# A change to a kernel

A Trainium2 kernel in raw Bass. Each change is traced through the code before it is run; then its result is given, and at the end why.

## The inputs

From the reference program:

~~~python
D_MODEL = 1024
BATCH = 1
SEQ = 512
DEPTH = 2
N_META = 16
CHUNK = 128
EPS = 1e-6
SSD_HEADS = 16
SSD_HEAD_DIM = 64
SSD_INNER = SSD_HEADS * SSD_HEAD_DIM
SSD_GROUPS = 4
SSD_STATE = 128
SSD_CONV = 4
SSD_XBC = SSD_INNER + 2 * SSD_GROUPS * SSD_STATE
RET_HEADS = 4
RET_QK_DIM = 256
RET_V_DIM = 256
RET_QK_WIDTH = RET_HEADS * RET_QK_DIM
RET_WIDTH = RET_HEADS * RET_V_DIM
SB_HEADS = 16
SB_HEAD_DIM = 64
SB_WIDTH = SB_HEADS * SB_HEAD_DIM
LRU_WIDTH = 1024
LRU_BLOCKS = 8
LRU_BLOCK = LRU_WIDTH // LRU_BLOCKS
LRU_CONV = 4
LRU_C = 8.0
FFN_DIM = 2816
FFN_CONV = 3
MIX0_IN = SSD_INNER + SSD_XBC + SSD_HEADS + 2 * RET_QK_WIDTH + 2 * RET_WIDTH
MIX0_OUT = SSD_INNER + RET_WIDTH
MIX1_IN = 3 * SB_WIDTH + 2 * LRU_WIDTH
MIX1_OUT = SB_WIDTH + LRU_WIDTH
kernel_name = 'hybrid_ssd_retention_stickbreak_rglru_block'
~~~

The reference program's inputs, by name, type and shape:

~~~text
x: float32 [1, 512, 1024]
meta_tokens: float32 [16, 1024]
l0_mix_norm: float32 [1024]
l0_w_in: float32 [1024, 7184]
l0_ssd_conv_w: float32 [4, 2048]
l0_ssd_conv_b: float32 [2048]
l0_ssd_dt_bias: float32 [16]
l0_ssd_a_log: float32 [16]
l0_ssd_d: float32 [16]
l0_ssd_norm: float32 [1024]
l0_ret_norm: float32 [1024]
l0_w_out: float32 [2048, 1024]
l0_ffn_norm: float32 [1024]
l0_ffn_w_in: float32 [1024, 5632]
l0_ffn_conv_w: float32 [3, 5632]
l0_ffn_conv_b: float32 [5632]
l0_ffn_w_out: float32 [2816, 1024]
l1_mix_norm: float32 [1024]
l1_w_in: float32 [1024, 5120]
l1_lru_conv_w: float32 [4, 1024]
l1_lru_conv_b: float32 [1024]
l1_lru_wa: float32 [8, 128, 128]
l1_lru_ba: float32 [1024]
l1_lru_wx: float32 [8, 128, 128]
l1_lru_bx: float32 [1024]
l1_lru_lambda: float32 [1024]
l1_w_out: float32 [2048, 1024]
l1_ffn_norm: float32 [1024]
l1_ffn_w_in: float32 [1024, 5632]
l1_ffn_conv_w: float32 [3, 5632]
l1_ffn_conv_b: float32 [5632]
l1_ffn_w_out: float32 [2816, 1024]
final_norm: float32 [1024]
~~~

## The kernel

This version passes the check below. Parts that the changes do not touch are left out, as marked.

~~~python
import concourse.bass as bass
from concourse import mybir
from contextlib import ExitStack
P = 128
D_MODEL, SEQ, N_META = 1024, 512, 16
T = SEQ + N_META
H2 = T // 2
FROM_MIX1, FROM_CONV1, FROM_OUT = 12, 14, N_META
KD = D_MODEL // P
EPS = 1e-6
SSD_HEADS, SSD_GROUPS, HEAD = 16, 4, 64
HPG = SSD_HEADS // SSD_GROUPS
RET_HEADS = 4
SB_SCALE = HEAD ** -0.5
# ... lines 15 to 19 left out
NT = 5
# ... lines 21 to 23 left out
CAUSAL = sum(WJ)
# ... lines 25 to 27 left out
BANKS = [(0, 512, 0), (1, 416, 512), (2, 416, 928)]
RET_PIECES = [(0, 0, 288, 0, 0, 0), (0, 288, 240, 1, 0, 288), (1, 128, 400, 2, 0, 528),
              (2, 256, 272, 1, 240, 928), (3, 384, 144, 0, 288, 1200), (4, 512, 16, 0, 432, 1344)]
SSD_OUT = (((0, 256, 0), (256, 272, 3)), ((0, 256, 1), (256, 272, 2)))
# ... lines 32 to 55 stand in the diff
                  ("ssd_cw", 64), ("ssd_cb", 16), ("ssd_norm", 8), ("ret_norm", 8),
                  ("f0_cw", 3 * 2 * KF), ("f0_cb", 2 * KF), ("f1_cw", 3 * 2 * KF), ("f1_cb", 2 * KF),
                  ("lru_cw", 32), ("lru_cb", 8), ("lru_ba", 8), ("lru_bx", 8), ("lru_lam", 8),
                  ("ssd_d", 16), ("ssd_dtb", 1), ("ssd_alog", 1)]:
# ... lines 60 to 67 left out
DT_ROWS, DT_GROUPS, DT_AT = 32, 4, 264
TQ = T // DT_GROUPS
EARLY = (tuple(range(8)), (0, 1, 2, 3, 8, 9, 10, 11))
LATE = tuple(tuple(k for k in range(16) if k not in e) for e in EARLY)
H_TILES = (slice(0, 1), slice(1, 2), slice(2, 4), slice(4, 6), slice(6, 8))
H_FIRST = {t.start: c for c, t in enumerate(H_TILES)}
ZEROS_AHEAD = 22
LAST_HALVES = (slice(N_META, N_META + 256), slice(N_META + 256, T))
OUT_RUNS = ((slice(0, 2), slice(2, 4), slice(4, 6), slice(6, 8)),
            (slice(0, 2), slice(2, 4), slice(4, 6), slice(6, 7), slice(7, 8)))
PIECE_BREAK = {0: 256, FROM_MIX1: 272}
# ... lines 79 to 88 left out
class Chain:
    def __init__(self, eng, sem):
        self.eng, self.sem, self.base, self.n = eng, sem, 0, 0
    def link(self, ins):
        ins.then_inc(self.sem, 1)
        self.n += 1
        self.eng.wait_ge(self.sem, self.base + self.n)
# ... lines 96 to 101 left out
def build(nc, x_h, vec_h, cst_h, dec_h, w_dt, w_ssd, w_ret, w_out0, w_fi0, w_fo0, w_l1, w_out1, w_fi1, w_fo1,
# ... lines 103 to 106 left out
    with ctx:
        def sb(name, shape, dt=f32, where=ctx):
            return where.enter_context(nc.sbuf_tensor(name, shape, dt))
# ... lines 110 to 121 left out
        late_eye = sb("late_eye", [P, P])
        ident, ones = cst[:, 0:P], cst[:, P:2 * P]
# ... lines 124 to 133 left out
        with scope() as mix:
            yT = sb("yT", [P, 16, T], f32, mix)
# ... lines 136 to 169 left out
                rq_lo = sb("rq_lo", [P, 2, T], f32r, s2)
                v_hi, v_lo = (sb(n, [P, LONG, 256], f32r, s2) for n in ("v_hi", "v_lo"))
                sdec_hi, sdec_lo = (sb(n, [P, OFF[LONG]], f32r, s2) for n in ("sdec_hi", "sdec_lo"))
# ... lines 173 to 179 stand in the diff
                sv_tok = [sb(f"sv_tok{s}", [P, NT, P], f32, s3) for s in range(2)]
                lbuf = sb("lbuf", [P, CAUSAL], f32, s3)
                reach = sb("reach", [P, CAUSAL], f32, s3)
                wts = [sb(f"wts{s}", [P, WTS], f32, s3) for s in range(2)]
                lt, lb = (sb(n, [P, T], f32, s3) for n in ("lt", "lb"))
# ... lines 185 to 196 left out
        sp_ = ctx.enter_context(nc.psum_tensor("small", [P, 4, 512], f32))
# ... lines 198 to 201 left out
        def pieces_of(t0):
            if T - t0 == 512:
                return [(0, t0, 512, 0)]
            at = PIECE_BREAK[t0]
            return [(0, t0, at - t0, 512 - (at - t0)), (1, at, T - at, 0)]
        def gout(s, t0=0):
            return flat(gp[s][:])[:, pieces_of(t0)[0][3]:pieces_of(t0)[0][3] + T - t0]
        sp_flat = flat(sp_[:])
        def pcol(name, c=0, n=1, rows=P):
            return vec[0:rows, bass.ds(COLS[name] + c, n)]
        cs_d = nc.dram_tensor("cs_scratch", [SSD_HEADS, T], f32, kind="Internal").ap()
# ... lines 213 to 220 left out
        v_seq, a_seq = sem("v_seq"), sem("a_seq")
# ... lines 222 to 249 left out
        z_done, l_done, reach_done, keys_done, wb_done, w_done, pv_done = (
            sem(n) for n in ("z_done", "l_done", "reach_done", "keys_done", "wb_done", "w_done", "pv_done"))
        lm_done, tvs_done, svmain_done, svtok_done, ysb_done, gu_done, gth_done, ylru_done = (
            sem(n) for n in ("lm_done", "tvs_done", "svmain_done", "svtok_done", "ysb_done", "gu_done", "gth_done", "ylru_done"))
        turned_in = sem("turned_in")
        prep_done, spl_done, spl_ln, zero_done = sem("prep_done"), sem("spl_done"), sem("spl_ln"), sem("zero_done")
        def send(eng, h, run):
            tiles, toks = OUT_RUNS[h][run], LAST_HALVES[h]
            eng.wait_ge(final_done, h * len(OUT_RUNS[0]) + run + 1)
            eng.dma_start(out[:, tiles, toks.start - N_META:toks.stop - N_META], yT[:, tiles, toks]).then_inc(out_done, 16)
        block = ctx.enter_context(nc.Block())
        @block.sync
        def _(sp):
            def unit(w, src, kt=KD):
                wait_count(sp, lo_done, w.v - 1)
                sp.dma_start(raw[w.par][:, 0:kt * P], src).then_inc(raw_in[w.par], 16)
            for c, tiles in enumerate(H_TILES):
                sp.dma_start(hT[:, tiles, :], x_h[:, tiles, :]).then_inc(h_in[c], 16)
# ... lines 268 to 280 left out
            def stream(base, n, src, kt=KD):
                with sp.Fori(0, n // 2) as i:
                    for s in range(2):
                        unit(At(2, i, base + s), src[2 * i + s], kt)
# ... lines 285 to 287 left out
            def turn_heads(i, b):
                if isinstance(i, int) and i == 0:
                    sp.wait_ge(zero_done, 1)
                for c, src, dst in ((0, qs[b % 2], q_turned), (1, ks[b % 2], k_turned)):
                    if isinstance(i, int):
                        t = At(10, i, T_L1 + 5 * b + c)
# ... lines 294 to 300 stand in the diff
                        if c == 4:
                            if isinstance(i, int):
                                sp.wait_ge(unit_done, W_L1)
# ... lines 304 to 330 left out
        def _(pe):
            def gemm(w, t, rhs_hi, rhs_lo, k0=0, kt=KD, first=True, last=True, ready=None, after=None, t0=0,
                     freed=None, psum=None, width=P):
                psum = gp[t.par] if psum is None else psum
                pe.wait_ge(lo_done, w.v + 1)
                if first:
                    wait_count(pe, pair_free[t.par], t.half)
                for k in range(kt):
                    if ready is not None:
                        pe.wait_ge(ready[0], ready[1] + k0 + k + 1)
                    cols = slice(k * P, k * P + width)
                    for n, (wp, rp) in enumerate(((whi, rhs_hi), (whi, rhs_lo), (wlo, rhs_hi))):
                        for h, q0, n_cols, c0 in pieces_of(t0):
                            ins = pe.matmul(psum[:, h, c0:c0 + n_cols], wp[w.par][:, cols], rp[:, k0 + k, q0:q0 + n_cols],
                                            start=first and k == 0 and n == 0,
# ... lines 346 to 348 left out
                    elif freed is not None:
                        ins.then_inc(freed, 1)
                    if after is not None:
# ... lines 352 to 361 left out
            def to_tokens(src, bank0, done):
                for i in range(NT):
                    for c in range(2):
                        ins = pe.transpose(sp_[0:SZ[i], bank0 + i // 2, (i % 2) * 256 + c * P:(i % 2) * 256 + (c + 1) * P],
                                           src[:, c, P * i:P * i + SZ[i]], ident)
                ins.then_inc(done, 1)
            def causal(keys, queries, done):
                for j, q0, n, b, c0, _ in PIECES:
                    ins = pe.matmul(sp_[0:SZ[j], b, c0:c0 + n], keys[:, P * j:P * j + SZ[j]], queries[:, q0:q0 + n],
                                    start=True, stop=True)
                ins.then_inc(done, 1)
            def ret_scores(r):
                pe.wait_ge(rlo_done, 2 * (r + 1))
                for j, q0, n, b, c0, _ in RET_PIECES:
                    for d in range(2):
                        for p, (kk, qq) in enumerate(((rk_hi, rq_hi), (rk_hi, rq_lo), (rk_lo, rq_hi))):
                            ins = pe.matmul(sp_[0:SZ[j], b, c0:c0 + n], kk[:, d, P * j:P * j + SZ[j]],
                                            qq[:, d, q0:q0 + n], start=d == 0 and p == 0, stop=d == 1 and p == 2)
                ins.then_inc(sc_done, 1)
            def zeros_ahead(n):
                pe.wait_ge(zeros_done, 1)
                for _ in range(n):
                    pe.matmul(sp_[:, 0, 0:448], eyes[:, 0:P], eyes[:], start=True, stop=True)
            def dt_products():
                pe.wait_ge(dtw_done, 1)
                for k in range(KD):
                    for g in range(DT_GROUPS):
                        ins = pe.matmul(sp_[DT_ROWS * g:DT_ROWS * (g + 1), 1, DT_AT:DT_AT + TQ], dtw[:, k, :],
                                        hT[:, k, TQ * g:TQ * (g + 1)], start=k == 0, stop=k == KD - 1,
                                        skip_group_check=True)
# ... lines 392 to 396 left out
            def dt_turned(k):
                if k == 2:
                    pe.wait_ge(cs_done, 1)
                    pe.wait_ge(third_done, 1)
                    for n, src in enumerate((dtx, csr)):
                        for i in range(NT):
                            ins = pe.transpose(sp_[0:SZ[i], 2, 80 * n + 16 * i:80 * n + 16 * i + 16],
                                               src[:, P * i:P * i + SZ[i]], ident[0:16, 0:16])
# ... lines 405 to 423 left out
            def ssd_values(g, c):
                pe.wait_ge(m_done, HPG * g + 2 * c + 2)
                for j in range(NT):
                    for q0, n, b in SSD_OUT[c]:
                        at, skip = max(q0, P * j), max(P * j - q0, 0)
                        if skip >= n:
                            continue
                        for e in range(2):
                            rows = slice(HEAD * e, HEAD * (e + 1))
                            ins = pe.matmul(sp_[rows, b, skip:n], x_dt[0:SZ[j], j, P * c + HEAD * e:P * c + HEAD * (e + 1)],
                                            dec[2 * c + e][0:SZ[j], OFF[j] + at - P * j:OFF[j] + q0 + n - P * j],
                                            start=j == 0, stop=P * (j + 1) >= min(q0 + n, T), skip_group_check=True)
# ... lines 436 to 451 left out
            def ret_values(c):
                for j in range(NT):
                    for q0, n, b in MIXED[c]:
                        at, skip = max(q0, P * j), max(P * j - q0, 0)
                        if skip >= n:
                            continue
                        cols, ch_ = slice(OFF[j] + at - P * j, OFF[j] + q0 + n - P * j), slice(c * P, (c + 1) * P)
# ... lines 459 to 461 left out
                        for p, (vv, ss) in enumerate(passes):
                            ins = pe.matmul(sp_[:, b, skip:n], vv[0:SZ[j], j, ch_], ss[0:SZ[j], cols],
                                            start=j == 0 and p == 0,
                                            stop=p == len(passes) - 1 and P * (j + 1) >= min(q0 + n, T),
                                            skip_group_check=True)
# ... lines 467 to 501 left out
            def project(wb, tb, rhs_hi, rhs_lo, kt, ready, per=2, t0=0, whole=True):
                def tile(i, s, first_pair):
                    for kh in range(per):
                        gemm(At(2 * per, i, wb + per * s + kh), At(2, i, tb + s), rhs_hi, rhs_lo, k0=kh * kt, kt=kt,
                             first=kh == 0, last=kh == per - 1, ready=ready if first_pair and s == 0 else None,
# ... lines 507 to 517 left out
                          after=norm_behind(n) if s == 0 else None, t0=t0)
                with pe.Fori(1, KF) as i:
                    for s in range(2):
                        hgemm(At(2, i, wb + s), At(2, i, tb + s), t0=t0)
            project(W_OUT0 + KD, T_OUT0 + KD, y_hi, y_lo, KD, (ylo_done, KD), per=1)
            ffn_in(W_FI0, T_FI0, 1)
            project(W_FO0, T_FO0, hid_hi, hid_lo, KH, (hlo_done, 0))
# ... lines 525 to 537 stand in the diff
                    ins = pe.matmul(sp_[:, bk, c0:c0 + w], never[:], eyes[:, e0:e0 + w], start=False, stop=True,
                                    skip_group_check=True)
                ins.then_inc(z_done, 1)
            def to_keys(n, e):
                head = 2 * n + e
# ... lines 543 to 562 stand in the diff
            def values_first(n, b):
# ... lines 564 to 570 stand in the diff
                    q0 = max(N_META, P * j)
                    for e in range(2):
                        c = head_rows(e)
                        ins = pe.matmul(sp_[c, 3, q0 - N_META:512], sv_tok[b][:, j, c],
                                        wts[e][:, SB_OFF[j]:SB_OFF[j] + T - q0], start=j == 0,
                                        stop=j == NT - 1, skip_group_check=True)
                ins.then_inc(pv_done, 1)
            def gates(n, b, half_n):
                wait_count(pe, w_done, n)
                pe.wait_ge(xc_done, n + 1)
                pe.wait_ge(gw_in[b], 16 * (half_n + 1))
                for gate, pieces in enumerate(GATE_PIECES):
                    for t0, w, bk, c0 in pieces:
                        ins = pe.matmul(sp_[:, bk, c0:c0 + w], gw[b][:, gate * P:(gate + 1) * P], xc[:, t0:t0 + w],
                                        start=True, stop=True, skip_group_check=True)
                ins.then_inc(gates_done, 1)
            def v_out(n):
                wait_count(pe, ysb_done, n - 1)
                for i in range(4):
                    pe.transpose(sp_[:, 3, P * i:P * (i + 1)], vs[:, P * i:P * (i + 1)], ident)
                for e, (bk, c0) in enumerate(V_LAST):
                    ins = pe.matmul(sp_[0:N_META, bk, c0:c0 + HEAD], vs[:, SEQ:T], ident[:, HEAD * e:HEAD * (e + 1)],
                                    start=True, stop=True)
                ins.then_inc(tvs_done, 1)
            def l1_small(i, b, unit, k):
                n = 2 * i + b
                before = not (isinstance(n, int) and n == 0)
                if (unit, k) == (0, 3) and before:
                    to_keys(n - 1, 1)
                if (unit, k) == (1, 2):
                    gates(n, b, i)
                if (unit, k) == (1, 5):
                    pe.wait_ge(tri_done, n + 1)
                    v_out(n)
                    scores(n, b, 0, (lambda: values_first(n - 1, 1 - b)) if before else None)
                    if before:
                        pe.wait_ge(svmain_done, n + 1)
                        values(n - 1, 1 - b)
                if (unit, k) == (3, 2):
                    to_keys(n, 0)
                if (unit, k) == (3, 4):
                    scores(n, b, 1)
# ... lines 613 to 629 left out
            for c in range(KD):
                def after(k):
# ... lines 632 to 635 left out
                    if c == 7 and k == 0:
                        values_first(7, 1)
# ... lines 638 to 643 left out
            def last_sums(h, src, start, stop):
                for i in range(2):
                    at = LAST_HALVES[h].start + P * i
                    ins = pe.matmul(sp_[:, 2 * h, i:i + 1], src[:, at:at + P], ones[:, 0:1], start=start and i == 0,
                                    stop=stop, skip_group_check=True)
                return ins
            def last_spread(h):
                pe.wait_ge(finv_done, h + 1)
                for i in range(2):
                    ins = pe.matmul(sp_[:, 2 * h + 1, P * i:P * (i + 1)],
                                    frs[:, 2 * h + i:2 * h + i + 1].to_broadcast([P, P]), ident, start=True, stop=True)
                ins.then_inc(fbc_done, 1)
            def last_tile(h, after):
                t = At(0, 0, T_FO1 + KD - 1)
                wait_count(pe, pair_free[t.par], t.half)
                for k in range(KF):
# ... lines 660 to 662 left out
                    cols = slice(k % KH * P, (k % KH + 1) * P)
                    for n, (wp, rp) in enumerate(((whi, hid_hi), (whi, hid_lo), (wlo, hid_hi))):
# ... lines 665 to 684 left out
        def _(act):
            ch = Chain(act, a_seq)
            def split_hi(w, kt=KD):
                act.wait_ge(raw_in[w.par], 16 * (w.half + 1))
                wait_count(act, unit_done, w.v - 1)
                act.activation(whi[w.par][:, 0:kt * P], raw[w.par][:, 0:kt * P], ACT.Copy).then_inc(hi_done, 1)
                act.wait_ge(hi_done, w.v + 1)
            def gained(n, m):
                act.activation(hn_hi[:, m, :], hT[:, m, :], ACT.Copy, scale=pcol(NORMS[n], m)).then_inc(nhi_done, 1)
# ... lines 694 to 717 left out
            for n, dst in enumerate(squares):
# ... lines 719 to 723 left out
            act.activation(aexp[:], pcol("ssd_alog", rows=16), ACT.Exp).then_inc(aexp_done, 1)
            ch.link(act.activation(nspt[:], pcol("lru_lam", 0, 8), ACT.Abs))
            act.wait_ge(dtx_done, 1)
            ch.link(act.activation(dtl, dtx, ACT.Abs))
            act.activation(nspt[:], nspt[:], ACT.Exp, scale=-1.0)
            ch.link(act.activation(dtl, dtl, ACT.Exp, scale=-1.0))
# ... lines 730 to 732 left out
            def load_bc(g):
                src = cs_d[bass.ds(HPG * g, HPG), :].unsqueeze(0).to_broadcast([P, HPG, T])
                act.dma_start(cs_bc[:], src).then_inc(bc_in, 16)
# ... lines 736 to 744 left out
            def ssd_small(g, step):
# ... lines 746 to 751 left out
                if step == 2:
# ... lines 753 to 755 left out
                    act.activation(cbs[0:SZ[4], FULL:CAUSAL], sp_[0:SZ[4], 2, 416:432], ACT.Copy).then_inc(cbs_done, 1)
# ... lines 757 to 784 left out
            def ssd_stage(g):
                for c in range(6):
                    back = c == 0 and not (isinstance(g, int) and g < 2)
# ... lines 788 to 807 left out
            def ret_small(r, step):
                if step == 2:
                    act.wait_ge(vtok_done, r + 1)
                    act.activation(v_hi[:], v_tok[:, 0:LONG, :], ACT.Copy).then_inc(vhi_done, 1)
                if step == 3:
                    act.wait_ge(sdec_done, r + 1)
                    act.activation(sdec_hi[:], sdec[:, 0:OFF[LONG]], ACT.Copy).then_inc(sdhi_done, 1)
                if step == 5:
# ... lines 816 to 818 left out
                    for c in range(2):
                        act.wait_ge(o_done, 2 * r + c + 1)
                        for q0, n, b in MIXED[c]:
                            ins = act.activation(osq[:, c, q0:q0 + n], sp_[:, b, 0:n], ACT.Square)
# ... lines 823 to 831 left out
            for c in range(8):
                back = {0: SSD_GROUPS - 2, 6: SSD_GROUPS - 1}
                if c == 0:
                    ssd_small(SSD_GROUPS - 1, 0)
                if c in back:
                    ssd_small(back[c], 6)
                split_hi(At(8, 0, W_RET + c + 1))
                if c in back:
                    ssd_small(back[c], 7)
# ... lines 841 to 848 left out
            def rotated_hi(dst, count):
                act.wait_ge(rot_done, count)
                act.activation(dst[:], rot[:], ACT.Copy).then_inc(rhi_done, 1)
# ... lines 852 to 867 left out
            def y_early(L, wb):
                for k, y in enumerate(EARLY[L]):
# ... lines 870 to 873 left out
                    act.activation(hn_hi[:, k, :], yT[:, y, :], ACT.Copy).then_inc(yhi_done, 1)
                split_hi(At(0, 0, wb + 1))
            def y_late(L, tiles):
                for k in tiles:
                    act.activation(y_hi[:, k, :], yT[:, LATE[L][k], :], ACT.Copy).then_inc(yhi_done, 1)
# ... lines 879 to 886 left out
            def project(wb, tb, kt, n, per=2, following=True):
                def tile(i, s, m, last=False):
# ... lines 889 to 901 left out
                    else:
                        act.wait_ge(sq_done, KD * n + m + 1)
                        act.activation(hT[:, m, N_META:T], hT[:, m, N_META:T], ACT.Copy,
# ... lines 905 to 912 left out
            def ffn_in(wb, tb, L):
                n = slice(FROM_CONV1 * L, T)
# ... lines 915 to 917 left out
                def hid(i):
                    act.wait_ge(hidf_done, KF * L + i)
                    act.activation(hid_hi[:, i - 1, n], hidf[:, n], ACT.Copy).then_inc(hhi_done, 1)
# ... lines 921 to 940 left out
            project(W_FO0, T_FO0, KH, 2)
            split_hi(At(10, 0, W_L1 + 1))
            inverse_root(2)
# ... lines 944 to 955 stand in the diff
            def load_exp():
                act.activation(idle_a[:, 0:1], eps_col[:], ACT.Exp)
            def load_log_exp():
# ... lines 959 to 961 left out
            def weigh(n, e):
                wait_count(act, pv_done, n)
                late = wts[e][0:N_META, SB_OFF[1]:SB_OFF[1] + NT * WTS_STEP].rearrange("p (j c) -> p j c", c=WTS_STEP)
                for k, tiles in enumerate(SB_BANKS):
# ... lines 966 to 978 stand in the diff
                for gate, dst in enumerate((tr, ti)):
                    for t0, w, bk, c0 in GATE_PIECES[gate]:
                        ins = act.activation(dst[:, t0:t0 + w], sp_[:, bk, c0:c0 + w], ACT.Tanh, scale=0.5,
# ... lines 982 to 989 left out
            def l1_v(n, b):
                act.wait_ge(tvs_done, n + 1)
                wait_count(act, pv_done, n - 1)
                act.activation(sv_tok[b][:, 0:4, :], sp_[:, 3, :].rearrange("p (i c) -> p i c", c=P),
                               ACT.Copy).then_inc(svmain_done, 1)
            def l1_v_last(n, b):
                for e, (bk, c0) in enumerate(V_LAST):
                    ins = act.activation(sv_tok[b][0:N_META, 4, HEAD * e:HEAD * (e + 1)],
# ... lines 998 to 1004 stand in the diff
            def hb_col(gate, n):
                return hb[:, gate, bass.ds(n, 1)]
            def nsp_col(n):
                return nsp[:, bass.ds(n, 1)]
            for c in range(1, 5):
# ... lines 1010 to 1014 left out
            def l1_block(i, b, out=0, following=6, turn=None):
# ... lines 1016 to 1018 left out
                before = not (isinstance(n, int) and n == 0)
                if before:
                    weigh(n - 1, 1)
                else:
                    split(1)
                split(2)
                l1_gates(n)
                l1_v(n, b)
                def between():
                    l1_v_last(n, b)
                    if before:
                        l1_first_out(n - 1)
                    else:
                        split(3)
                def behind():
                    if before:
                        split(3)
                        l1_heads_out(n - 1)
                load_log_exp()
                soft(n, 0, between, behind)
                weigh(n, 0)
                split(4)
                def last():
                    split(5)
                    if turn is not None:
# ... lines 1044 to 1058 left out
            act.wait_ge(pv_done, 8)
            l1_first_out(7)
# ... lines 1061 to 1073 left out
            for h, toks in enumerate(LAST_HALVES):
# ... lines 1075 to 1077 left out
                act.activation(hT[:, KD - 1, toks], hT[:, KD - 1, toks], ACT.Copy,
# ... lines 1079 to 1085 left out
        def _(ve):
            ch = Chain(ve, v_seq)
            def split_lo(w, kt=KD):
                ve.wait_ge(hi_done, w.v + 1)
                n = slice(0, kt * P)
# ... lines 1091 to 1097 left out
            def add_squares(n, m, s, first=False):
                ve.wait_ge(sq_done, KD * n + m + 1)
                if first:
# ... lines 1101 to 1107 left out
            def evacuate(w, t, dst, scale=None, t0=0):
                ve.wait_ge(unit_done, w.v + 1)
                if scale is None:
# ... lines 1111 to 1114 left out
            def conv(dst, src, taps, w0, b0, link, done, t0=0):
                dst = dst[:, t0:T] if t0 else dst
                link(ve.tensor_scalar(dst, src[:, t0 + taps - 1:taps - 1 + T], w0(taps - 1), b0, ALU.mult, ALU.add))
                for k in range(taps - 2, -1, -1):
                    ins = ve.scalar_tensor_tensor(dst, src[:, t0 + k:k + T], w0(k), dst, ALU.mult, ALU.add)
                    if k:
                        link(ins)
                ins.then_inc(done, 1)
            ve.memset(eyes[:], 0.0).then_inc(zeros_done, 1)
            for src in conv_in:
                ve.memset(src[:, 0:3], 0.0)
# ... lines 1126 to 1138 left out
            for n, src in enumerate(squares):
                ve.wait_ge(sq_done, 2 * n + 4)
                ch.link(ve.tensor_tensor(sums, sums, src, ALU.add))
# ... lines 1142 to 1145 left out
            def dt_in():
                ve.wait_ge(dtp_done, 1)
                for g in range(DT_GROUPS):
                    rows, cols = slice(DT_ROWS * g, DT_ROWS * g + SSD_HEADS), slice(TQ * g, TQ * (g + 1))
                    ins = ve.tensor_tensor(dtx[:, cols], sp_[rows, 1, DT_AT:DT_AT + TQ], rstd[rows, cols], ALU.mult)
                ins.then_inc(dtx0_done, 1)
                ve.wait_ge(dtx0_done, 1)
                ve.tensor_scalar(dtx, dtx, pcol("ssd_dtb", rows=16), None, ALU.add).then_inc(dtx_done, 1)
            def dt_sums():
                ve.wait_ge(dtl_done, 1)
                ch.link(ve.scalar_tensor_tensor(dtx, dtx, 0.0, dtl, ALU.max, ALU.add))
                ve.wait_ge(aexp_done, 1)
                ch.link(ve.tensor_scalar(dtl, dtx, aexp[:, 0:1], -1.0, ALU.mult, ALU.mult))
# ... lines 1159 to 1166 left out
            def ssd_conv(g, c):
# ... lines 1168 to 1174 left out
                conv(xcv[:, c, :], ub[:, c % 2, :], 4, lambda k: pcol("ssd_cw", 4 * ct + k), pcol("ssd_cb", ct),
                     ch.link, conv_done)
            def bc4(ap, n):
                return ap.unsqueeze(3).to_broadcast([n, ap.shape[1], HPG, HEAD])
# ... lines 1179 to 1261 left out
            for e in range(2):
                rows = slice(HEAD * e, HEAD * (e + 1))
# ... lines 1264 to 1351 left out
            def ret_small(r, step):
# ... lines 1353 to 1382 left out
                if step == 5:
                    ve.wait_ge(gs_done, 2 * (r + 1))
                    for c in range(2):
                        ve.wait_ge(osq_done, 2 * r + c + 1)
                        gain = pcol("ret_norm", 2 * r + c)
                        for q0, n, b in MIXED[c]:
                            ins = ve.scalar_tensor_tensor(yT[:, 8 + 2 * r + c, q0:q0 + n], sp_[:, b, 0:n], gain,
                                                          gr[:, c, q0:q0 + n], ALU.mult, ALU.mult)
                        ins.then_inc(yg_done, 1)
                    ve.tensor_tensor(acc[:], osq[:, 0, :], osq[:, 1, :], ALU.add).then_inc(osum_done, 1)
                if step == 7:
                    ve.wait_ge(ors_done, r + 1)
                    ve.wait_ge(yg_done, 2 * (r + 1))
                    for c in range(2):
                        y = yT[:, 8 + 2 * r + c, :]
                        ins = ve.tensor_tensor(y, y, acc[:], ALU.mult)
                    ins.then_inc(yret_done, 1)
            def ret_stage(r):
                for c in range(8):
                    split_lo(At(8, r, W_RET + c + 1))
                    if c == 0:
                        ret_tile(r - 1, 7)
                        if isinstance(r, int) and r == 1:
                            rotated_lo(rq_lo, rq_hi, 1)
                            rotate(0, kr, 3, ch.link)
# ... lines 1408 to 1416 left out
                    if c == 4:
                        rotate(r, qr, 1, ch.link)
                    if c == 6:
                        rotate(r, kr, 3, ch.link)
            for c in range(8):
                ssd_slot(SSD_GROUPS - 1, c, At(8, 0, W_RET + c + 1),
                         lambda t: ssd_tile(SSD_GROUPS - 1, 5) if t < 0 else ret_tile(0, t), lambda t: None)
                if c == 7:
                    ve.wait_ge(tab_in, 32)
                    rotate(0, qr, 1, ch.link)
# ... lines 1427 to 1435 left out
            def y_low(dst_hi, dst_lo, k, y, count):
                ve.wait_ge(yhi_done, count + k + 1)
                ve.tensor_tensor(dst_lo[:, k, :], yT[:, y, :], dst_hi[:, k, :].bitcast(f32),
                                 ALU.subtract).then_inc(ylo_done, 1)
            def y_early(L, between):
                for k, y in enumerate(EARLY[L]):
# ... lines 1442 to 1444 left out
            def y_late(L, tiles):
                for k in tiles:
# ... lines 1447 to 1460 left out
            def project(wb, tb, kt, n, per=2, following=True, t0=0):
                def tile(i, s, m, last=False):
# ... lines 1463 to 1471 left out
                    add_squares(n, m, s, first=isinstance(m, int) and m == 0)
# ... lines 1473 to 1481 left out
            def ffn_in(wb, tb, L):
                t0 = FROM_MIX1 * L
                kept = slice(FROM_CONV1 * L, T)
                def f_conv(i, half, dst, done):
# ... lines 1486 to 1490 left out
                    conv(dst[:], ubf[half], 3, lambda k: pcol(f"f{L}_cw", 3 * ct + k), pcol(f"f{L}_cb", ct),
                         ch.link, done, t0=FROM_CONV1 * L)
# ... lines 1493 to 1504 left out
                ch.link(ins)
# ... lines 1506 to 1528 left out
            ffn_in(W_FI0, T_FI0, 0)
            project(W_FO0, T_FO0, KH, 2)
            split_lo(At(10, 0, W_L1 + 1))
# ... lines 1532 to 1545 stand in the diff
            def l1_tile(i, b, c):
                n = 2 * i + b
                w, t = At(10, i, W_L1 + 5 * b + c), At(10, i, T_L1 + 5 * b + c)
# ... lines 1549 to 1554 left out
                dst = (qs[b % 2][:], ks[b % 2][:], vs, gt, ubx[:, 3:3 + T])[c]
                t0 = FROM_MIX1 if c in (0, 3) else 0
                evacuate(w, t, dst[:, t0:T], SB_SCALE if c == 0 else None, t0=t0)
            def lru_in(i, b):
# ... lines 1559 to 1562 left out
                conv(xc, ubx, 4, lambda k: pcol("lru_cw", 4 * n + k), pcol("lru_cb", n), ch.link, xc_done)
            def gelu_in(n):
                wait_count(ve, ylru_done, n)
                ch.link(ve.tensor_tensor(ge, gt, gt, ALU.mult))
                ch.link(ve.tensor_scalar(ge, ge, 0.044715, 1.0, ALU.mult, ALU.add))
                ve.tensor_tensor(ge, ge, gt, ALU.mult).then_inc(gu_done, 1)
            def lru_var(n):
                ve.wait_ge(la_done, n + 1)
                ve.scalar_tensor_tensor(ti, ti, 1.0, xc, ALU.add, ALU.mult)
                ch.link(ve.tensor_tensor(lb[:], la, la, ALU.mult))
                ch.link(ve.scalar_tensor_tensor(lb[:], lb[:], 1.0, lt[:], ALU.add, ALU.mult))
                ve.tensor_scalar(lb[:], lb[:], 0.0, None, ALU.min).then_inc(lb_done, 1)
            def gelu_out(n):
                ve.wait_ge(gth_done, n + 1)
                ch.link(ve.scalar_tensor_tensor(ge, ge, 1.0, gt, ALU.add, ALU.mult))
            def lru_out(n):
# ... lines 1579 to 1581 left out
                ch.link(ve.tensor_tensor_scan(acc[:], la, lb[:], 0.0, ALU.mult, ALU.add))
                ve.scalar_tensor_tensor(yT[:, 8 + n, :], ge, 0.5, acc[:], ALU.mult, ALU.mult).then_inc(ylru_done, 1)
# ... lines 1584 to 1588 left out
            def l1_block(i, b, out=0, following=6, turn=None):
# ... lines 1590 to 1597 left out
                before = not (isinstance(n, int) and n == 0)
# ... lines 1599 to 1603 left out
                if not before:
                    split(1)
                if before:
# ... lines 1607 to 1611 left out
                if not before:
                    split(3)
                soft(n, 0, (lambda: split(3)) if before else None)
# ... lines 1615 to 1620 left out
                if turn is not None:
# ... lines 1622 to 1650 left out
            for h, toks in enumerate(LAST_HALVES):
# ... lines 1652 to 1662 left out
                for tiles in OUT_RUNS[h]:
                    n = tiles.stop - tiles.start
                    ve.tensor_tensor(yT[:, tiles, toks], hT[:, tiles, toks],
# ... lines 1666 to 1668 left out
        def _(po):
# ... lines 1670 to 1683 left out
            for s in range(2):
                po.memset(qs[s][:, 0:FROM_MIX1], 0.0)
            po.memset(gt[:, 0:FROM_MIX1], 0.0)
            po.memset(ubx[:, 0:3], 0.0)
            for s in range(2):
# ... lines 1689 to 1695 stand in the diff
    import numpy as np
    import concourse.bacc as bacc
    from concourse.bass_utils import run_bass_kernel_spmd as run
    a = {k: np.asarray(v) for k, v in inputs.items()}
    def units(w, cols, kts):
        res = []
        for c in cols:
            k0 = 0
            for kt in kts:
                blk = w[k0 * P:(k0 + kt) * P, c:c + P]
                res.append(blk.reshape(kt, P, P).transpose(1, 0, 2).reshape(P, kt * P))
                k0 += kt
# ... lines 1708 to 1711 left out
    def rows(v):
# ... lines 1713 to 1717 left out
    parts = {"mix0": per_channel(a["l0_mix_norm"]), "ffn0": per_channel(a["l0_ffn_norm"]),
# ... lines 1719 to 1727 left out
             "ssd_dtb": rows(a["l0_ssd_dt_bias"]), "ssd_alog": rows(a["l0_ssd_a_log"])}
# ... lines 1729 to 1742 left out
    z0, x0, b0, c0 = 0, 1024, 2048, 2560
    dt0, q0 = 3072, 3088
    ssd_cols = [c for g in range(SSD_GROUPS) for c in (x0 + 256 * g, x0 + 256 * g + P, b0 + P * g, c0 + P * g,
                                                       z0 + 256 * g, z0 + 256 * g + P)]
    ret_cols = [q0 + 1024 * n + 256 * r + P * d for r in range(RET_HEADS) for n in range(4) for d in range(2)]
# ... lines 1748 to 1750 left out
    def out_units(w, layer):
        rows = w.reshape(16, P, D_MODEL)
        return np.concatenate([units(rows[list(half)].reshape(-1, D_MODEL), oc, [KD])
# ... lines 1754 to 1761 left out
    named = {f"in_{n}": v for n, v in enumerate(arrays)}
# ... lines 1763 to 1768 left out
~~~

## The check

Each version is built for the chip and then run in the instruction-level simulator with its race detector on. The run must end, and the outputs must be finite and agree with the reference within bounds. A version can fail by a data race, a semaphore race, a deadlock, NaN or inf, wrong values, a read of memory that it has not written, or a refusal by the build. The simulator fills memory that was never written with NaN and refuses most reads of bytes that still belong to an earlier tile. The race detector takes semaphore waits and drains, with what follows from them, as order. Queue order serves between TensorE's matmuls and transposes, except in the row-tile case below; on another engine it does not order a compute instruction's write after an earlier compute instruction's read, whatever the distance. It also counts as data races, when nothing orders them, two engines on one PSUM bank and 32-partition quadrant, reads included; two matmuls from different row tiles of one tiling mode into one bank and quadrant; and two Pool instructions in which different Q7 cores both read or both write the same 16 partitions, the cores being counted from each operand's start partition. A wait on an engine's compute instruction covers its earlier compute instructions. Most reads of SBUF or PSUM bytes last written under another tensor's name are refused, padding included.

## Change 1, to the kernel above

~~~diff
--- before.py
+++ after.py
@@ -32,24 +32,24 @@
 MIXED = (((0, 256, 0), (256, 272, 1)), ((0, 256, 2), (256, 272, 3)))
 LONG = 3
 LOG_EXP_SET = 6
-V_LAST = ((1, 416), (2, 432))
+V_LAST = ((2, 336), (2, 400))
 FIRST = slice(480, 480 + 16)
 GATE_PIECES = (((0, 280, 0, 0), (280, 248, 1, 0)), ((0, 280, 2, 0), (280, 248, 1, 248)))
-SB_ROWS = ((400, 528, 0, 0), (272, 400, 528, 528), (144, 272, 1024, 928), (16, 144, 1296, 1200), (0, 16, 1440, 1344))
-SB_PIECES = [(400, 0, 512, 0, 0), (144, 0, 272, 2, 0), (16, 0, 144, 2, 272), (0, 0, N_META, 2, 416),
-             (400, 512, N_META, 1, 0), (272, 0, 400, 1, N_META)]
-SB_RUNS = ((1024, 432, 928, SB_ROWS[2:]), (0, 928, 0, SB_ROWS[:2]))
-SB_MASKS = ((0, 400, 0, 112), (1, 0, 112, N_META), (1, 288, 0, P), (2, 144, 0, 288))
-SB_TURNED = 272
+SB_ROWS = ((400, 528, 0), (144, 272, 528), (16, 144, 800), (0, 16, 944), (272, 400, 960))
+SB_RUNS = ((0, 528, SB_ROWS[:1]), (528, 832, SB_ROWS[1:]))
+SB_PIECES = [(400, 0, 512, 0, 0, True), (144, 0, 272, 1, 16, True), (16, 0, 144, 1, 288, False),
+             (0, 0, 16, 1, 432, False), (272, 64, 336, 2, 0, True), (400, 512, 16, 1, 0, False),
+             (272, 0, 64, 1, 448, False)]
+SB_MASKS = ((0, 400, 0, 112), (1, 0, 112, N_META), (1, 160, 0, 288), (2, 208, 0, P))
+SB_OWN, SB_FIRST_ROWS = (800, 528, 960, 0), 944
 SB_NEVER = 2.0 ** 100
 KEY_AT, LATE_AT = (0, 592, 1024, 1280), 512
 WTS_STEP = 400
 WTS = 512 + 5 * WTS_STEP
 SB_OFF = [0] + [512 + WTS_STEP * j for j in range(4)]
 SB_FIRST = slice(WTS - WTS_STEP, WTS - WTS_STEP + N_META)
-SB_BANKS = (((0, 512, 0),), ((1024, 256, SB_OFF[2] + N_META), (1280, 128, SB_OFF[3] + N_META)),
-            ((592, 384, SB_OFF[1] + N_META),))
-SB_ORDER = (0, 2, 1)
+SB_BANKS = (((0, 512, 0),), ((592, 384, SB_OFF[1] + N_META),),
+            ((1024, 256, SB_OFF[2] + N_META), (1280, 128, SB_OFF[3] + N_META)))
 COLS = {}
 _n = 0
 for _name, _k in [("mix0", KD), ("ffn0", KD), ("mix1", KD), ("ffn1", KD), ("final", KD),
@@ -173,7 +173,7 @@
             with scope() as s3:
                 qs = [sb(f"qs{s}", [P, T], f32, s3) for s in range(2)]
                 ks = [sb(f"ks{s}", [P, T], f32, s3) for s in range(2)]
-                q_turned, k_turned = (sb(n, [P, SB_TURNED], f32, s3) for n in ("q_turned", "k_turned"))
+                q_turned, k_turned = (sb(n, [P, T], f32, s3) for n in ("q_turned", "k_turned"))
                 vs, gt, xc, tr = vr[:, 0, :], vr[:, 1, :], gr[:, 0, :], gr[:, 1, :]
                 ubx = ub[:, 0, 0:3 + T]
                 gw = [sb(f"gw{s}", [P, 2 * P], f32, s3) for s in range(2)]
@@ -294,7 +294,7 @@
                         sp.wait_ge(pair_free[t.par], t.half + 1)
                     for e in range(2):
                         sp.dma_start(dst[HEAD * (1 - e):HEAD * (2 - e), :],
-                                     src[HEAD * e:HEAD * (e + 1), 0:SB_TURNED]).then_inc(turned_in, 16)
+                                     src[HEAD * e:HEAD * (e + 1), :]).then_inc(turned_in, 16)
             def l1_pair(i):
                 for b in range(2):
                     for c in range(5):
@@ -525,13 +525,13 @@
             def scores(n, b, e, behind=None):
                 if e == 0:
                     pe.wait_ge(turned_in, 64 * (n + 1))
-                for q0, k0, w, bk, c0 in SB_PIECES:
-                    if e == 1 and c0 == 0:
-                        pe.wait_ge(wb_done, 3 * n + SB_ORDER.index(bk) + 1)
-                    at = HEAD * (e if bk < 2 else 1 - e)
-                    kk, qq = (ks[b], qs[b]) if bk < 2 else (k_turned, q_turned)
+                else:
+                    pe.wait_ge(wb_done, n + 1)
+                for q0, k0, w, bk, c0, first in SB_PIECES:
+                    at = HEAD * (1 - e if bk == 1 else e)
+                    kk, qq = (k_turned, q_turned) if bk == 1 else (ks[b], qs[b])
                     pe.matmul(sp_[:, bk, c0:c0 + w], qq[at:at + HEAD, q0:q0 + P],
-                              kk[at:at + HEAD, k0:k0 + w], start=c0 == 0, stop=True, skip_group_check=True)
+                              kk[at:at + HEAD, k0:k0 + w], start=first, stop=True, skip_group_check=True)
                 if behind is not None:
                     behind()
                 for bk, c0, e0, w in SB_MASKS:
@@ -543,20 +543,18 @@
                 if e == 0:
                     pe.wait_ge(svtok_done, n + 1)
                 pe.wait_ge(reach_done, head + 1)
-                for tiles in ((0,), (2, 3), (1,)):
+                for tiles in ((0,), (1,), (2, 3)):
                     if tiles == (1,):
                         for j in range(1, NT):
-                            _, w, _, at = SB_ROWS[4 - j]
-                            c0 = LATE_AT + N_META * (j - 1)
-                            pe.transpose(sp_flat[0:N_META, c0:c0 + P], reach[:, at + w - N_META:at + w], late_eye[:])
-                        _, _, _, at = SB_ROWS[4]
+                            at, c0 = SB_OWN[j - 1] + P * j, LATE_AT + N_META * (j - 1)
+                            pe.transpose(sp_flat[0:N_META, c0:c0 + P], reach[:, at:at + N_META], late_eye[:])
                         c0 = LATE_AT + N_META * 4
-                        pe.transpose(sp_flat[0:N_META, c0:c0 + P], reach[:, at:at + N_META], ident)
+                        pe.transpose(sp_flat[0:N_META, c0:c0 + P], reach[:, SB_FIRST_ROWS:SB_FIRST_ROWS + N_META],
+                                     ident)
                     for j in tiles:
                         for i in range(j, 4):
-                            _, _, _, at = SB_ROWS[3 - i]
-                            c0 = KEY_AT[j] + P * (i - j)
-                            ins = pe.transpose(sp_flat[:, c0:c0 + P], reach[:, at + P * j:at + P * (j + 1)], ident)
+                            at, c0 = SB_OWN[i] + P * j, KEY_AT[j] + P * (i - j)
+                            ins = pe.transpose(sp_flat[:, c0:c0 + P], reach[:, at:at + P], ident)
                     ins.then_inc(keys_done, 1)
             def head_rows(e):
                 return slice(HEAD * e, HEAD * (e + 1))
@@ -564,7 +562,7 @@
                 pe.wait_ge(w_done, n + 1)
                 for e in range(2):
                     c = head_rows(e)
-                    pe.matmul(sp_[c, 1, FIRST], sv_tok[b][:, 0, c], wts[e][:, SB_FIRST], start=False, stop=True,
+                    pe.matmul(sp_[c, 2, FIRST], sv_tok[b][:, 0, c], wts[e][:, SB_FIRST], start=False, stop=True,
                               skip_group_check=True)
             def values(n, b):
                 for j in range(NT):
@@ -944,12 +942,12 @@
             act.wait_ge(spl_done, 1)
             def soft(n, e, between, behind=None):
                 act.wait_ge(z_done, 2 * n + e + 1)
-                for z0, w, at, _ in SB_RUNS:
-                    ins = act.activation(lbuf[:, at:at + w], sp_flat[:, z0:z0 + w], ACT.Abs)
+                for at, w, _ in SB_RUNS:
+                    ins = act.activation(lbuf[:, at:at + w], sp_flat[:, at:at + w], ACT.Abs)
                 ch.link(ins)
                 ch.link(act.activation(lbuf[:], lbuf[:], ACT.Exp, scale=-1.0))
                 between()
-                for _, w, at, _ in SB_RUNS:
+                for at, w, _ in SB_RUNS:
                     act.activation(lbuf[:, at:at + w], lbuf[:, at:at + w], ACT.Ln, bias=1.0).then_inc(l_done, 1)
                 if behind is not None:
                     behind()
@@ -966,13 +964,10 @@
                     act.wait_ge(keys_done, 3 * (2 * n + e) + k + 1)
                     for c0, w, at in tiles:
                         ins = act.activation(wts[e][:, at:at + w], sp_flat[:, c0:c0 + w], ACT.Exp, scale=-1.0)
-                    if k == 2:
+                    if k == 1:
                         ins = act.activation(late[:, :, 0:N_META], sp_flat[0:N_META, LATE_AT:LATE_AT + NT * N_META]
                                              .rearrange("p (j c) -> p j c", c=N_META), ACT.Exp, scale=-1.0)
-                    if e == 0:
-                        ins.then_inc(wb_done, 1)
-                if e == 1:
-                    ins.then_inc(w_done, 1)
+                ins.then_inc((wb_done, w_done)[e], 1)
             def l1_gates(n):
                 act.wait_ge(gates_done, n + 1)
                 wait_count(act, lm_done, n)
@@ -998,7 +993,7 @@
                                          sp_[0:N_META, bk, c0:c0 + HEAD], ACT.Copy)
                 ins.then_inc(svtok_done, 1)
             def l1_first_out(n):
-                act.activation(yT[:, n, 0:N_META], sp_[:, 1, FIRST], ACT.Copy)
+                act.activation(yT[:, n, 0:N_META], sp_[:, 2, FIRST], ACT.Copy)
             def l1_heads_out(n):
                 act.wait_ge(pv_done, n + 1)
                 act.activation(yT[:, n, N_META:T], sp_[:, 3, :], ACT.Copy).then_inc(ysb_done, 1)
@@ -1532,14 +1527,14 @@
             inverse_root(2)
             def soft(n, e, between=None):
                 first = 2 * (2 * n + e)
-                for k, (z0, w, at, rows) in enumerate(SB_RUNS):
+                for k, (at, w, rows) in enumerate(SB_RUNS):
                     ve.wait_ge(l_done, first + k + 1)
-                    ch.link(ve.scalar_tensor_tensor(lbuf[:, at:at + w], sp_flat[:, z0:z0 + w], 0.0, lbuf[:, at:at + w],
+                    ch.link(ve.scalar_tensor_tensor(lbuf[:, at:at + w], sp_flat[:, at:at + w], 0.0, lbuf[:, at:at + w],
                                                     ALU.min, ALU.subtract, reverse1=True))
                     if k == 1 and between is not None:
                         between()
-                    for _, keys, c0, m0 in rows:
-                        back = slice(m0 + keys - 2, m0 - 1 if m0 else None, -1)
+                    for _, keys, c0 in rows:
+                        back = slice(c0 + keys - 2, c0 - 1 if c0 else None, -1)
                         ins = ve.tensor_tensor_scan(reach[:, back], sp_flat[:, c0 + keys - 1:c0:-1], lbuf[:, back],
                                                     SB_NEVER, ALU.add, ALU.add)
                 ins.then_inc(reach_done, 1)
@@ -1689,7 +1684,7 @@
                 po.memset(sv_tok[s][:, 4, :], 0.0)
                 for at in SB_OFF[1:] + [SB_FIRST.start]:
                     po.memset(wts[s][:, at:at + N_META], 0.0)
-            for _, keys, _, at in SB_ROWS:
+            for _, keys, at in SB_ROWS:
                 ins = po.memset(reach[:, at + keys - 1:at + keys], SB_NEVER)
             ins.then_inc(zero_done, 1)
 def kernel(**inputs):
~~~

### Trace

1. The diff, in order.
 - Constants: `V_LAST` moves to bank 2, columns 336 and 400. `SB_ROWS`, `SB_RUNS`, `SB_PIECES`, `SB_MASKS` and `SB_BANKS` are re-laid, `SB_OWN` and `SB_FIRST_ROWS` are added, and `SB_TURNED` and `SB_ORDER` go.
 - SBUF: `q_turned` and `k_turned` grow to T columns, and their DMAs copy all columns.
 - PE: `scores` gets one `wb_done` wait, turned operands for bank 1 and an explicit `start`. `to_keys` gets a new tile order and new offsets. `values_first` writes bank 2.
 - ACT: `soft`, `weigh` (one increment per head) and `l1_first_out` (bank 2).
 - VE: `soft` uses one offset for PSUM and SBUF.
 - Pool: the `SB_ROWS` unpacking in the `reach` memset.

2. Do the pieces tile the new layout? Flat positions:
 - (400,0,512) takes 0..512 and (400,512,16) takes 512..528.
 - (144,0,272) in bank 1 from 16 takes 528..800.
 - (16,0,144) takes 800..944 and (0,0,16) takes 944..960.
 - (272,0,64) in bank 1 from 448 takes 960..1024, and (272,64,336) in bank 2 takes 1024..1360.

 The sum is 528+272+144+16+400 = 1360, the old total as well. No column is missed or written twice, and each piece stays in one bank.

3. Are the `start` flags right?
 - Bank 1 starts with the (144,...) piece. The later pieces at 288, 432, 0 and 448 have `start=False`. By the Trainium skill's PSUM page the first flag clears the bits of the whole bank in every quadrant written (here all four), so the later ones overwrite.
 - Banks 0 and 2 have one piece each, with `start=True`.

4. Do the masks fall on the diagonals?
 - Queries 400: keys 400..512 at bank 0 column 400 (`eyes` 0..112), and keys 512..528 at bank 1 column 0 (`eyes` 112..128).
 - Queries 144: key 144 at 16+144 = 160, `eyes` from 0.
 - Then column 288 (keys 0..16 of queries 16) meets `eyes` 128, 304 meets 144 and 432 meets 272. The old run from 144 paired them alike: 272 with 128, 288 with 144, 416 with 272.
 - Queries 272: key 272 at 272-64 = 208, width 128, ending at 336.

 All bits in those columns are set, so the masks add.

5. Do row tiles mix within a bank? `at = HEAD * (1 - e if bk == 1 else e)`: for e=0, banks 0 and 2 use rows 0..63 and bank 1 uses 64..127. For e=1 they swap. No bank sees both inside one call. Between the calls stands `pe.wait_ge(wb_done, n + 1)`, which follows from `z_done`, `reach_done` and `keys_done`, so the two row tiles are ordered by semaphores.

6. Are the turned operands complete? Head e of `src` lands in rows `HEAD * (1 - e)` of `dst`, where bank 1 reads it. Queries reach 400+128 = 528 and keys reach 528. The DMA now copies 528 columns of both. Columns 0..11 of `qs` are memset by Pool before `zero_done`, and the rest is evacuated before `pair_free`. Four DMAs of 16 match `64 * (n + 1)`. Overwriting for block n waits on SP for `z_done` 2n, which `scores(n-1, ., 1)` raises with its last mask, and a wait on an engine's compute instruction covers its earlier compute instructions.

7. Growth is 256 columns × 4 bytes × 2 = 2048 bytes per partition. The total cannot be formed from the printed lines. What the Pool program waits for before its memsets at the shifted addresses is left out too.

8. Semaphore counts. `wb_done` rises once per n, by the last activation of `weigh(n, 0)`, and `scores(n, ., 1)` waits for n+1: 1 at n=0, 4 at n=3, 8 at n=7. `w_done` rises once per n with e=1, which suits `gates` (n) and `values_first` (n+1). Could the later, coarser wait close a cycle? `weigh(n, 0)` needs only `keys_done` from `to_keys(n, 0)` at unit (3,2), ahead of (3,4) on the PE. No cycle.

9. `to_keys` offsets. Own blocks: i=0 at 800 (queries 16), i=1 at 528 (144), i=2 at 960 (272), i=3 at 0 (400). Late columns: j=1 reads 800+128 = 928..944, the row's last 16; j=4 reads 512..528. First rows are 944..960. The tile order is now bank 0, then 512..592 and 592..976 in bank 1, then 1024..1408 in bank 2. `SB_BANKS` follows it, and `if k == 1` reads the late columns after the second `keys_done`, which follows the bank 1 transposes. The PE is then in bank 2 while ACT reads bank 1. No conflict.

10. Bank 2 occupancy in a block. `v_out` writes 336..464 on rows 0..15 after `tri_done`. Scores then fill 0..336, clearing bits but not data. `values_first` writes 480..496 with `start=False`: does it add onto the old value? The bank 2 piece just before it cleared those bits, so it overwrites. In the last call, at c=7, `scores(7, ., 1)` has cleared them since the previous use, and `gates` touches only 0..280 of bank 2 and the transposes only 0..384. They stay clear.

11. Do ACT and VE meet in bank 2? ACT runs `Abs`, `Exp`, then `between()` with `l1_v_last` and `l1_first_out`, both reading bank 2, and only then the `Ln` that raises `l_done`. VE reads PSUM after `l_done`, so those reads are finished. `behind()` reads bank 3 only. The PE writes bank 2 next in `to_keys(n, 0)`, after `svtok_done` and `reach_done`, the latter implying the `l1_first_out` read. For block 7, `l1_first_out(7)` waits for `pv_done` 8. The second half of out1 needs tile 7 of `yT`, and therefore that read.

12. VE scans: row (272,400,960) uses `back` from 1358 down to 960, 399 elements, with `sp_flat` 1359 down to 961, 399 elements. Row 0 gives 526..0 against 527..1. The seeds at 527, 799, 943, 959 and 1359 are memset by Pool. Run 0 holds row 0 alone, so its scan needs only the first `Ln`. The second run's rows lie in 528..1360, linked before their scans.

13. Weighing. Layout, masks, bits, row tiles and counts all agree. What remains is the unprinted space total with 2 KiB of growth. The riskiest new access is `values_first` into bank 2 beside `V_LAST` and the scores. The `start=True` piece of bank 2 closes its value, and the ACT order before `l_done` closes its reads. The forecast is a pass.

Verdict before the run: it passes the check (chance of passing: 88 in 100).

### Result

The version passed the check. It also gave the right result on a Trainium2 chip.

## Why change 1 passed

A near version failed with a data race:

~~~text
PsumBankConflict: PSUM bank conflict (core 0): Activation READ(small) and the earlier PE WRITE(small) both use PSUM bank 6, partitions 0-31, and nothing orders them: the earlier instruction is PE instruction #7838 and engine Activation is only synchronized with PE instructions through #7837.
Prior Instruction I-5412 :  PE Matmult wait:S[w_done]>=1 out=[dt.float32@small_set+1504:[[2048, 64], [1, 16]]] in=[dt.float32@wts0_set+2112:[[2512, 128], [1, 16]], dt.float32@sv_tok0_set:[[640, 128], [1, 64]]] start_tensor_calc=False stop_tensor_calc=True tile_size=(128, 64) tile_position=(0, 0) 
[cut]
~~~

From that version to this one:

~~~diff
--- before.py
+++ after.py
@@ -523,5 +523,5 @@
             ffn_in(W_FI0, T_FI0, 1)
             project(W_FO0, T_FO0, hid_hi, hid_lo, KH, (hlo_done, 0))
-            def scores(n, b, e):
+            def scores(n, b, e, behind=None):
                 if e == 0:
                     pe.wait_ge(turned_in, 64 * (n + 1))
@@ -533,4 +533,6 @@
                     pe.matmul(sp_[:, bk, c0:c0 + w], qq[at:at + HEAD, q0:q0 + P],
                               kk[at:at + HEAD, k0:k0 + w], start=first, stop=True, skip_group_check=True)
+                if behind is not None:
+                    behind()
                 for bk, c0, e0, w in SB_MASKS:
                     ins = pe.matmul(sp_[:, bk, c0:c0 + w], never[:], eyes[:, e0:e0 + w], start=False, stop=True,
@@ -599,7 +601,6 @@
                     pe.wait_ge(tri_done, n + 1)
                     v_out(n)
-                    scores(n, b, 0)
+                    scores(n, b, 0, (lambda: values_first(n - 1, 1 - b)) if before else None)
                     if before:
-                        values_first(n - 1, 1 - b)
                         pe.wait_ge(svmain_done, n + 1)
                         values(n - 1, 1 - b)
@@ -995,4 +996,5 @@
                 act.activation(yT[:, n, 0:N_META], sp_[:, 2, FIRST], ACT.Copy)
             def l1_heads_out(n):
+                act.wait_ge(pv_done, n + 1)
                 act.activation(yT[:, n, N_META:T], sp_[:, 3, :], ACT.Copy).then_inc(ysb_done, 1)
             def hb_col(gate, n):
@@ -1020,11 +1022,11 @@
                 def between():
                     l1_v_last(n, b)
-                    if not before:
+                    if before:
+                        l1_first_out(n - 1)
+                    else:
                         split(3)
                 def behind():
                     if before:
                         split(3)
-                        act.wait_ge(pv_done, n)
-                        l1_first_out(n - 1)
                         l1_heads_out(n - 1)
                 load_log_exp()
~~~

The riskiest place is `values_first`, whose output moves to `sp_[c, 2, FIRST]`. That shares bank 2 with the second `soft` run and with both `V_LAST` pieces. In the code `behind()` stands before the `SB_MASKS` matmuls, and the last of these raises `z_done`. ACT waits `2 * n + e + 1` there before its `Abs`, `l1_v_last` and `l1_first_out`, so one wait covers the early write.

In the near version `values_first` came after `scores` had raised `z_done`. The message fits: ACT is synchronized through PE #7837 (likely the last mask), and the write is #7838, at offset 1504 = 2 * 512 + 480, waiting for `w_done` 1, hence block 1. The message does not name the read. It is likely `Abs` on the second run or `l1_v_last`, because `l1_first_out` there stood behind `pv_done`.

The deciding rule, two engines on one bank and quadrant need an order even at disjoint columns, is in the message and in the Trainium skill's PSUM page.

The value holds because the bank 2 score piece with `start=True` clears the bits at columns 480 to 496 and `values_first` then overwrites. Later PE writes in `to_keys` wait for `reach_done`, which follows ACT's reads through `l_done`.

The trace in hindsight. Steps 10 and 11 decided it, but only in part: they close the value and the ACT reads against later writes. Neither they nor step 13 says that `behind()` precedes the masks, so that `z_done` covers the `values_first` write before ACT reads the bank. That is the fault of the near version. Step 8 is false in one sentence: `weigh(n, 0)` does not need only `keys_done`, because it first runs `wait_count(act, pv_done, n)`. Its conclusion stands, since the PE raises that count in `values(n - 1, 1 - b)` at unit (1,5), ahead of (3,4). The layout total 1360, the mask pairings, the scan lengths 399 and 527 and the 2048 bytes recount correctly. Step 7's space total and step 11's closing claim on out1 and tile 7 rest on left-out lines. The pass settles the space, and the run found no race there.

To carry over. When a matmul's output moves to another PSUM bank, check that the wait which releases that bank's later readers on another engine covers the matmul (its own increment or that of a later compute instruction of its engine will do), even where the columns are disjoint.
